# A change to a kernel

A Trainium2 kernel in raw Bass. Each change is traced through the code before it is run; then its result is given, and at the end why.

## The inputs

From the reference program:

~~~python
D_MODEL = 1024
BATCH = 1
SEQ = 1024
DEPTH = 1
D_MIX = 1024
HEAD_DIM = 64
BLOCK = 128
A_HEADS = 8
A_KV_HEADS = 2
A_REP = A_HEADS // A_KV_HEADS
A_WIDTH = A_HEADS * HEAD_DIM
WINDOW = 128
B_HEADS = 8
B_NOPE = 64
B_ROPE = 32
B_V = 64
B_WIDTH = B_HEADS * B_V
Q_LORA = 384
KV_LORA = 256
ROPE_BASE = 10000.0
EPS = 1e-6
IN_SIZES = (
    A_WIDTH,
    A_KV_HEADS * HEAD_DIM,
    A_KV_HEADS * HEAD_DIM,
    A_WIDTH,
    Q_LORA,
    KV_LORA,
    B_ROPE,
    B_WIDTH,
)
IN_COLS = int(sum(IN_SIZES))
kernel_name = "hymba_swa_sink_alibi_mla_encoder"
_drawn_inputs = setup_inputs
def setup_inputs(seed: int = 0) -> dict:
    key = jax.random.key(seed)
    ks = jax.random.split(key, 12)
    f32 = jnp.float32
    x = jax.random.normal(ks[0], (BATCH, SEQ, D_MODEL), f32)
    norm_mix = 1.0 + 0.01 * jax.random.normal(ks[1], (DEPTH, D_MODEL), f32)
    w_in = jax.random.normal(ks[2], (DEPTH, D_MODEL, IN_COLS), f32) * D_MODEL ** -0.5
    attn_sink = 0.5 * jax.random.normal(ks[3], (DEPTH, A_HEADS), f32)
    q_a_norm = 1.0 + 0.01 * jax.random.normal(ks[4], (DEPTH, Q_LORA), f32)
    w_uq = jax.random.normal(ks[5], (DEPTH, Q_LORA, B_HEADS * (B_NOPE + B_ROPE)), f32) * Q_LORA ** -0.5
    kv_a_norm = 1.0 + 0.01 * jax.random.normal(ks[6], (DEPTH, KV_LORA), f32)
    w_ukv = jax.random.normal(ks[7], (DEPTH, KV_LORA, B_HEADS * (B_NOPE + B_V)), f32) * KV_LORA ** -0.5
    w_out = jax.random.normal(ks[8], (DEPTH, D_MIX, D_MODEL), f32) * D_MIX ** -0.5
    final_norm = 1.0 + 0.01 * jax.random.normal(ks[9], (D_MODEL,), f32)
    return {"x": x, "norm_mix": norm_mix, "w_in": w_in, "attn_sink": attn_sink,
            "q_a_norm": q_a_norm, "w_uq": w_uq, "kv_a_norm": kv_a_norm, "w_ukv": w_ukv,
            "w_out": w_out, "final_norm": final_norm}
def setup_inputs(seed=0):
    import zlib
    import numpy as np
    out = dict(_drawn_inputs(seed))
    spreads = {}
    factors = {'norm_mix': 8.0, 'attn_sink': 8.0, 'q_a_norm': 8.0, 'kv_a_norm': 8.0, 'final_norm': 5.694}
    for name, (base, spread) in spreads.items():
        noise = np.random.default_rng([zlib.crc32(name.encode()), seed]).standard_normal(out[name].shape)
        drawn = base * np.exp(spread * noise) if base else spread * noise
        out[name] = __import__('jax').numpy.asarray(drawn.astype(out[name].dtype))
    for name, factor in factors.items():
        out[name] = (out[name] * factor).astype(out[name].dtype)
    return out
~~~

## The kernel

This version passes the check below. Parts that the changes do not touch are left out, as marked.

~~~python
from contextlib import ExitStack
import numpy as np
import concourse.bass as bass
from concourse import mybir
F32 = mybir.dt.float32
F32R = mybir.dt.float32r
ALU = mybir.AluOpType
ACT = mybir.ActivationFunctionType
AX = mybir.AxisListType
P = 128
SEQ = 1024
D = 1024
NT = SEQ // P
KT = D // P
HALF = 512
HEADS = 8
HD = 64
GROUPS = 2
REP = HEADS // GROUPS
ROPE = 32
HR = ROPE // 2
QK = HD + ROPE
QL = 384
KVL = 256
QLT = QL // P
KVLT = KVL // P
LT = QLT + KVLT
A_SCALE = HD ** -0.5
B_SCALE = QK ** -0.5
EPS = 1e-6
MASKED = 1e30
QA, KA, VA, GA, CQ = 0, 512, 640, 768, 1280
CKV = CQ + QL
KR = CKV + KVL
GB = KR + ROPE
NA = P + QL
NW = NA + KVL + ROPE
BASE = 16512
POOL_R = 3
SLOPE = [2.0 ** -(h + 1) for h in range(HEADS)]
def f(ap):
    return ap.bitcast(F32)
def encoder(nc, x, norm_mix, w_in, attn_sink, q_a_norm, w_uq, kv_a_norm, w_ukv, w_out, final_norm,
            rope_nat, rope_q, dist, out):
    q_scr = nc.dram_tensor("q_nope_scratch", [HEADS * HD, SEQ], F32, kind="Internal").ap()
    qr_scr = nc.dram_tensor("q_rope_scratch", [2, P, SEQ], F32, kind="Internal").ap()
    k_scr = nc.dram_tensor("k_nope_scratch", [HEADS * HD, SEQ], F32, kind="Internal").ap()
    kr_scr = nc.dram_tensor("k_rope_scratch", [ROPE, SEQ], F32, kind="Internal").ap()
    t_scr = nc.dram_tensor("t_scratch", [2, 4, HALF, HALF], F32, kind="Internal").ap()
    v_scr = nc.dram_tensor("v_scratch", [SEQ, HEADS * HD], F32, kind="Internal").ap()
    with ExitStack() as ctx:
        def sem(name):
            return ctx.enter_context(nc.semaphore(name))
        def at(name, kb, shape, dt=F32):
            return nc.alloc_sbuf_tensor_at(name, shape, dt, offset=BASE + int(kb * 1024))
# ... lines 56 to 101 left out
        Y = at("Y", 165, [P, KT, SEQ])
# ... lines 103 to 120 left out
        def operand(name, kbs):
            return [at(f"{name}{k}", kb, [P, HALF], F32R) for k, kb in enumerate(kbs)]
        SETS = [
# ... lines 124 to 133 left out
        sq_o = [at(f"sq_o{i}", kb, [P, HALF]) for i, kb in enumerate((113, 205))]
        g_fin = at("g_fin", 201, [P, D])
        oss = stat[:, 36:40]
        ssq, var, rms, rstd = (stat[:, 8 * i:8 * i + 8] for i in range(4))
        sq_b = stat[:, 48:49]
        lss, lvar, lrms, lrstd = (stat[:, 32 + 2 * i:34 + 2 * i] for i in range(4))
        def w_col(kind, u):
            c = 48 + 24 * (u % 2) + 4 * kind
            return stat[:, c:c + 4]
        nm_b, sum_b, r_b = stat[:, 40:44], stat[:, 44:48], stat[:, 32:36]
        ps = ctx.enter_context(nc.psum_tensor("ps", [P, 8, HALF], F32))
        s_id = sem("ident_ready")
        s_gmix, s_glat, s_rnat, s_rq, s_sink, s_dist, s_gfin = (
            sem(n) for n in ("g_mix_in", "g_lat_in", "rope_nat_in", "rope_q_in", "sink_in", "dist_in",
                             "g_fin_in"))
# ... lines 149 to 187 left out
        s_pp, s_acc = sem("product_done"), sem("accumulated")
        s_xa = [sem(f"x_again{i}") for i in range(4)]
        s_oadd, s_oss, s_ogain, s_ovar, s_orms, s_orstd, s_on0, s_on1 = (sem(n) for n in (
            "out_added", "out_ssq", "out_gained", "out_var", "out_rms", "out_rstd", "out_half0", "out_half1"))
        s_out = [sem(f"out_stored{i}") for i in range(2)]
        UP = []
        for half in range(2):
# ... lines 195 to 197 left out
        UP_BANK = (6, 7, 2, 3, 4, 5, 0, 1)
        BY_DVE = ("r", "v")
        UP_LAST = [max(j for j in range(len(UP)) if UP_BANK[j % 8] == b) for b in (6, 7)]
        N_Q = 1 + max(j for j, job in enumerate(UP) if job[0] in ("q", "r"))
        def wait_up_copied(eng, j):
            dve = UP[j][0] in BY_DVE
            n = sum(1 for k in UP[:j + 1] if (k[0] in BY_DVE) == dve)
            if UP[j][0] == "r" and UP[j][1] == 0:
                n += 1
            eng.wait_ge(s_upd if dve else s_upa, n)
        def wait_all_stored(eng):
            for i in range(4):
                eng.wait_ge(s_st[i], 16 * len(range(i, len(UP), 4)))
        M_COLS = [KA] + [QA + P * i for i in range(4)] + [GA + P * i for i in range(4)] \
            + [GB + P * i for i in range(4)]
        NM = len(M_COLS)
        N_WIN_JOB = 2 * (NM - 5)
        def beside(s):
            if s == 0:
                return N_WIN_JOB, range(KT)
            return N_WIN_JOB + (s + 1) // 2, range(4 * ((s + 1) % 2), 4 * ((s + 1) % 2) + 4)
        def g_bank(g):
            return 6 + g % 2 if g < N_WIN_JOB else 6
        def w_keys(u):
            n = u // GROUPS
            return range(max(n - 1, 0), min(n + 2, NT))
        W_UNITS = NT * GROUPS
        W_FIRST = [sum(len(w_keys(v)) for v in range(u)) for u in range(W_UNITS + 1)]
        A11, A21, A12, A22 = ([Y[:, r + k, c:c + HALF] for k in range(4)]
                              for r, c in ((0, 0), (0, HALF), (4, 0), (4, HALF)))
        B11, B21, B22 = ([w[:, k, c:c + HALF] for k in range(4)]
                         for w, c in ((wo_raw, 0), (wo_raw2, 0), (wo_raw2, HALF)))
        S3 = [s3_t[:, k, :] for k in range(4)]
        S1, S2, S4 = A21, A11, A11
        P1, P7, P6, P4, P5, P3, P2 = range(7)
        SET_OF = (0, 1, 2, 0, 1, 2, 0)
        T_OF = {P7: 3, P6: 2, P4: 4, P5: 1}
        WT_POOL, WT_PARTS = (2, 3, 5, 6), (3, 6, 9, 11)
        def wait_product(eng, i):
            eng.wait_ge(s_pp, 4 * (i + 1))
        def acc(t, c):
            if t < 4:
                return acc_a[:, 0, t, :] if c == 0 else acc_b[:, 0, t, :]
            return acc_a[:, 1, t - 4, :] if c == 1 else acc_b[:, 1, t - 4, :]
        OUT_ORDER = (4, 5, 6, 7, 0, 1, 2, 3)
        def first_half(t):
            return 0 if t >= 4 else 1
        B_UNITS = HEADS * NT
        B_GROUPS = B_UNITS // 4
        def nat_banks(t):
            return 2 + 2 * (t % 3), 3 + 2 * (t % 3)
        block = ctx.enter_context(nc.Block())
        @block.sync
        def _(sp):
            def load_x(t):
                if t >= 2:
                    sp.wait_ge(s_xn, 2 * (t - 1))
                sp.dma_start(x_in[:, t % 2, :], x[t * P:(t + 1) * P, :]).then_inc(s_x[t % 2], 16)
            def load_wn(k):
                if k >= 3:
                    sp.wait_ge(s_wnr, 2 * (k - 2))
                rows = w_in[k * P:(k + 1) * P, :]
                sp.dma_start(wn_raw[:, k % 3, P:NW], rows[:, CQ:GB]).then_inc(s_wn[k % 3], 16)
                sp.dma_start(wn_raw[:, k % 3, 0:P], rows[:, VA:VA + P]).then_inc(s_wn[k % 3], 16)
# ... lines 262 to 289 left out
            def load_w(m):
                if m >= 2:
                    sp.wait_ge(s_wr, m - 1)
                elif m == 0:
                    sp.wait_ge(s_uq, 1)
                sp.dma_start(w_raw[:, m % 2, :, :],
                             w_in[:, M_COLS[m]:M_COLS[m] + P].rearrange("(k p) c -> p k c", p=P)) \
                    .then_inc(s_w[m % 2], 16)
# ... lines 298 to 315 left out
            def load_wt(k):
                if k == 0:
                    sp.wait_ge(s_up, len(UP))
                else:
                    sp.wait_ge(s_wts, 4 * k)
                for i in range(2):
                    sp.dma_start(wt_raw[:, i, :], w_out[(4 * i + k) * P:(4 * i + k + 1) * P, :]).then_inc(s_wti, 16)
            def store_wt(k):
                for i in range(4):
                    dst = t_scr[:, i, k * P:(k + 1) * P, :]
                    sp.wait_ge(s_wth, 4 * k + i + 1)
                    sp.dma_start(dst[0], f(wt_hi[:, i, :])).then_inc(s_wto[i], 16)
                    sp.wait_ge(s_wtl, 4 * k + i + 1)
                    sp.dma_start(dst[1], f(wt_lo[:, i, :])).then_inc(s_wto[i], 16)
# ... lines 330 to 349 left out
            def load_qk(h):
                if h >= 2:
                    sp.wait_ge(s_sp, 2 * (h - 1))
                elif h == 1:
                    sp.wait_ge(s_h0l, 2)
                sp.dma_start(q_raw[0:HD, :], q_scr[h * HD:(h + 1) * HD, :]).then_inc(s_qki, 16)
                for i in range(2):
                    sp.dma_start(q_raw[HD + i * HR:HD + (i + 1) * HR, :],
                                 qr_scr[i, h * HR:(h + 1) * HR, :]).then_inc(s_qki, 16)
                sp.dma_start(k_raw[0:HD, :], k_scr[h * HD:(h + 1) * HD, :]).then_inc(s_qki, 16)
# ... lines 360 to 366 left out
            for k in range(4):
                sp.dma_start(wo_raw[:, k, :], w_out[k * P:(k + 1) * P, 0:HALF]).then_inc(s_woi[k], 16)
            sp.dma_start(g_fin[:, :], final_norm.partition_broadcast(P)).then_inc(s_gfin, 16)
            sp.wait_ge(s_sp2, HEADS)
            for k in range(4):
                sp.dma_start(wo_raw2[:, k, :], w_out[(4 + k) * P:(5 + k) * P, :]).then_inc(s_woi2, 16)
            def load_again(i, tile, th, c):
                src = x[th * HALF:(th + 1) * HALF, c * HALF:(c + 1) * HALF]
                sp.dma_start(tile, src.rearrange("(t p) c -> p t c", p=P)).then_inc(s_xa[i], 16)
            def load_parts(i, part):
                t = T_OF[i]
                for k in range(4):
                    dst = f(SETS[SET_OF[i]][2 + part][k][:, :])
                    sp.dma_start(dst, t_scr[part, t - 1, k * P:(k + 1) * P, :]).then_inc(s_tin[t], 16)
# ... lines 381 to 409 left out
        def _(pool):
            def split(raw, hi, lo, done_hi, n_hi, done):
                nc.gpsimd.tensor_scalar(hi, raw, 1.0, 1.0, ALU.mult, ALU.mult).then_inc(done_hi, 1)
                pool.wait_ge(done_hi, n_hi)
                last = nc.gpsimd.tensor_tensor(lo, raw, f(hi), ALU.subtract)
                if done is not None:
                    last.then_inc(done, 1)
                return last
# ... lines 418 to 456 left out
            def split_w(m):
                pool.wait_ge(s_w[m % 2], 16 * (m // 2 + 1))
                if m < 2:
                    pool.wait_ge(s_up, N_Q)
                else:
                    pool.wait_ge(s_g, 2 * (m - 1))
                split(w_raw[:, m % 2, :, :], w_hi[:, m % 2, :, :], w_lo[:, m % 2, :, :], s_wh, m + 1, s_wr)
            def probs_w(u):
                pool.wait_ge(s_wrd, u + 1)
                w = len(w_keys(u)) * P
                for r in range(POOL_R):
                    nc.gpsimd.tensor_scalar(p_w[:, u % 2, r, 0:w], p_w[:, u % 2, r, 0:w], w_col(5, u)[:, r:r + 1],
                                            0.5, ALU.mult, ALU.mult).then_inc(s_wp, 1)
            def gate_w(u):
                n, g = u // GROUPS, u % GROUPS
                if g == 0:
                    pool.wait_ge(s_ge, N_WIN_JOB)
                else:
                    pool.wait_ge(s_ge, N_WIN_JOB + 1 + (n >= NT // 2))
                pool.wait_ge(s_wo, u + 1)
                y = Y[:, 2 * g:2 * g + 2, n * P:(n + 1) * P]
                nc.gpsimd.tensor_tensor(y, y, o_w[:, u % 2, :, :], ALU.mult).then_inc(s_wy, 1)
            def sums_wt(k):
                pool.wait_ge(s_wti, 32 * (k + 1))
# ... lines 481 to 484 left out
                t1, t2, t3, t4 = (wt_sum[:, i, :] for i in range(4))
                nc.gpsimd.tensor_tensor(t1, b12, b11, ALU.subtract).then_inc(s_wts, 1)
                nc.gpsimd.tensor_tensor(t3, b22, b12, ALU.subtract).then_inc(s_wts, 1)
                pool.wait_ge(s_wts, 4 * k + 1)
                nc.gpsimd.tensor_tensor(t2, b22, t1, ALU.subtract).then_inc(s_wts, 1)
                pool.wait_ge(s_wts, 4 * k + 3)
                nc.gpsimd.tensor_tensor(t4, b21, t2, ALU.subtract).then_inc(s_wts, 1)
            for m in range(NM - 3):
                split_w(m)
# ... lines 494 to 506 left out
            def split_piece(h, i):
                hp = h % 2
                if i in (0, 3):
# ... lines 510 to 514 left out
                    nc.gpsimd.tensor_scalar(hi[:, hp, :], raw[:, :], 1.0, 1.0, ALU.mult,
                                            ALU.mult).then_inc(s_sph, 1)
                elif i < 6:
                    raw, hi, lo = (q_raw, q_hi, q_lo) if i < 3 else (k_raw, k_hi, k_lo)
# ... lines 519 to 531 left out
            def probs_b(U):
                pool.wait_ge(s_br, U + 1)
                nc.gpsimd.tensor_scalar(p_b[:, (U + 1) % 4, :], p_b[:, (U + 1) % 4, :], r_b[:, U % 4:U % 4 + 1], 0.5,
                                        ALU.mult, ALU.mult).then_inc(s_bp, 1)
            def gate_b(j, c):
                pool.wait_ge(s_bo, 4 * j + c + 3)
                if j == 0 and c == 0:
                    pool.wait_ge(s_ge, 2 * NM)
                y = Y[:, 4 + j, c * HALF:(c + 1) * HALF]
                nc.gpsimd.tensor_tensor(y, y, o_b[:, c, :], ALU.mult).then_inc(s_by, 1)
            def first_b_hi(k):
                pool.wait_ge(s_woi[k], 16)
                nc.gpsimd.tensor_scalar(SETS[0][2][k][:, :], B11[k], 1.0, 1.0, ALU.mult, ALU.mult).then_inc(s_bh1, 1)
            def first_b_lo(k):
                pool.wait_ge(s_bh1, k + 1)
                nc.gpsimd.tensor_tensor(SETS[0][3][k][:, :], B11[k], f(SETS[0][2][k][:, :]), ALU.subtract)
            def first_a_lo(k):
                pool.wait_ge(s_ah, k + 1)
                nc.gpsimd.tensor_tensor(SETS[0][1][k][:, :], A11[k], f(SETS[0][0][k][:, :]),
                                        ALU.subtract).then_inc(s_al1, 1)
            def b_lo(i, k, raw, n):
                hi, lo = SETS[SET_OF[i]][2][k], SETS[SET_OF[i]][3][k]
                pool.wait_ge(s_bh, n + k + 1)
                nc.gpsimd.tensor_tensor(lo[:, :], raw[k], f(hi[:, :]), ALU.subtract).then_inc(s_bl, 1)
            for U in range(B_UNITS + 8):
                if U < B_UNITS:
# ... lines 558 to 560 left out
                G = (U - 10) // 4
                if U >= 10 and (U - 10) % 4 == 0 and G % 4 >= 2:
                    gate_b(G // 4, G % 2)
                V = U - (B_UNITS - NT)
                if V == 0:
                    pool.wait_ge(s_bs, B_UNITS - NT)
                if V in (0, 1):
                    first_b_hi(2 * V)
                    first_b_hi(2 * V + 1)
                if 2 <= V < 6:
                    first_b_lo(V - 2)
                if 6 <= V < 10:
                    first_a_lo((2, 0, 1, 3)[V - 6])
            pool.wait_ge(s_woi2, 64)
            wait_product(pool, P6)
            for k in range(4):
                b_lo(P3, k, B22, 0)
            wait_product(pool, P4)
            for k in range(4):
                b_lo(P2, k, B21, 4)
        @block.scalar
        def _(act):
            def h_hi(t):
                for a in range(2):
                    act.wait_ge(s_xT, 2 * t + a + 1)
                    nc.scalar.activation(hT_hi[:, 4 * a:4 * a + 4, t * P:(t + 1) * P],
                                         ps[:, a, :].rearrange("p (k c) -> p k c", c=P),
                                         ACT.Copy).then_inc(s_hhi, 1)
            act.wait_ge(s_id, 2)
            nc.scalar.activation(oss[:, 0:1], ident[:, 0:1], ACT.Sqrt)
            def square_x(t):
                act.wait_ge(s_x[t % 2], 16 * (t // 2 + 1))
                if t >= 2:
                    act.wait_ge(s_xT, 2 * (t - 1))
                if t == 0:
                    nc.scalar.activation(x_n[:, 0, 0:HALF], x_in[:, 0, 0:HALF], ACT.Square, scale=D ** -0.5,
                                         accum_out=ssq[:, 0:1]).then_inc(s_ssq, 1)
                else:
                    nc.scalar.activation(x_n[:, t % 2, :], x_in[:, t % 2, :], ACT.Square,
                                         accum_out=ssq[:, t:t + 1]).then_inc(s_ssq, 1)
                act.wait_ge(s_var, t + 1)
                nc.scalar.activation(rms[:, t:t + 1], var[:, t:t + 1], ACT.Sqrt).then_inc(s_rms, 1)
            def wn_hi_k(k):
                act.wait_ge(s_wn[k % 3], 32 * (k // 3 + 1))
                nc.scalar.activation(wn_hi[:, k, :], wn_raw[:, k % 3, :], ACT.Copy).then_inc(s_wnh, 1)
            def keep_g(a):
                act.wait_ge(s_xn, a + 3)
                nc.scalar.activation(g_mix[:, a * HALF:(a + 1) * HALF], ps[:, 6 + a, :],
                                     ACT.Copy).then_inc(s_gmix, 1)
            def lat_hi(t):
                act.wait_ge(s_lT, t + 1)
                nc.scalar.activation(latT_hi[:, 0:4, t * P:(t + 1) * P],
                                     ps[:, 0, :].rearrange("p (k c) -> p k c", c=P), ACT.Copy)
                nc.scalar.activation(latT_hi[:, 4, t * P:(t + 1) * P], ps[:, 1, 0:P],
                                     ACT.Copy).then_inc(s_lhi, 1)
            def lat_stats(t):
# ... lines 617 to 622 left out
                nc.scalar.activation(lat[:, t % 2, 0:QL], ps[:, a, P:NA], ACT.Square,
                                     accum_out=lss[:, 0:1]).then_inc(s_va, 1)
                act.wait_ge(s_pB, t + 1)
                nc.scalar.activation(kr_n[:, t, :], ps[:, b, KVL:KVL + ROPE], ACT.Copy)
                nc.scalar.activation(lat[:, t % 2, QL:QL + KVL], ps[:, b, 0:KVL], ACT.Square,
                                     accum_out=lss[:, 1:2]).then_inc(s_lss, 1)
                if t >= 2:
                    lat_hi(t - 2)
                act.wait_ge(s_lvar, t + 1)
                nc.scalar.activation(lrms, lvar, ACT.Sqrt).then_inc(s_lrms, 1)
            square_x(0)
            wn_hi_k(0)
# ... lines 635 to 663 left out
            for j, (kind, t, h) in enumerate(UP):
# ... lines 665 to 670 left out
                if kind == "q":
                    nc.scalar.activation(stage[:, j % 4, :], ps[:, UP_BANK[j % 8], :], ACT.Copy,
                                         scale=B_SCALE).then_inc(s_upa, 1)
                else:
                    nc.scalar.activation(stage[0:n, j % 4, :], ps[0:n, UP_BANK[j % 8], :],
# ... lines 676 to 693 left out
            def exp_w(u, r):
                w = len(w_keys(u)) * P
                act.wait_ge(s_wm, REP * u + r + 1)
                p = p_w[:, u % 2, r, 0:w]
                nc.scalar.activation(p, p, ACT.Exp, bias=w_col(0, u)[:, r:r + 1], scale=-1.0,
                                     accum_out=w_col(3, u)[:, r:r + 1])
            def exp_sink_w(u):
                act.wait_ge(s_wnm, u + 1)
                nc.scalar.activation(w_col(4, u), w_col(2, u), ACT.Exp).then_inc(s_we, 1)
            def pT_w_hi(c):
                act.wait_ge(s_wT, c + 1)
                if c >= 2:
                    act.wait_ge(s_wpv, c - 1)
                nc.scalar.activation(pT_wh[:, c % 2, :], ps[:, 4 + c % 2, :], ACT.Copy).then_inc(s_wTh, 1)
            def o_w_lo(u):
                act.wait_ge(s_wpv, W_FIRST[u + 1])
                if u >= 1:
                    act.wait_ge(s_wo, u)
                nc.scalar.activation(ol_w[:, :], ps[HD:P, 7, :], ACT.Copy).then_inc(s_wol, 1)
            def hi_wt(k):
                act.wait_ge(s_wts, 4 * (k + 1))
                for i in range(4):
                    if k >= 1:
                        act.wait_ge(s_wto[i], 32 * k)
                    nc.scalar.activation(wt_hi[:, i, :], wt_sum[:, i, :], ACT.Copy).then_inc(s_wth, 1)
# ... lines 719 to 722 left out
            def head0_hi():
                act.wait_ge(s_qki, 64)
                act.wait_ge(s_krl, 16)
                act.wait_ge(s_ws, REP * W_UNITS)
                nc.scalar.activation(k_hi[:, 0, :], k_raw[:, :], ACT.Copy).then_inc(s_h0, 1)
                nc.scalar.activation(q_hi[:, 0, :], q_raw[:, :], ACT.Copy).then_inc(s_h0, 1)
# ... lines 729 to 750 left out
            def exp_b(U):
                act.wait_ge(s_bm, U + 1)
                if U >= 4:
                    act.wait_ge(s_bT, 2 * (U - 3))
                b = 2 * (U % 2)
                nc.scalar.activation(p_b[:, (U + 1) % 4, :], ps[:, b:b + 2, :].rearrange("p b c -> p (b c)"), ACT.Exp,
                                     bias=nm_b[:, U % 4:U % 4 + 1],
                                     accum_out=sum_b[:, U % 4:U % 4 + 1]).then_inc(s_be, 1)
            def pT_b_hi(U, a):
                act.wait_ge(s_bT, 2 * U + a + 1)
                G = U // 4
                if U % 4 == 0 and a == 0 and G >= 2:
                    act.wait_ge(s_bpv, G - 1)
                nc.scalar.activation(pT_hi[:, G % 2, 4 * a:4 * a + 4, U % 4 * P:(U % 4 + 1) * P],
                                     ps[:, 4 + a, :].rearrange("p (k c) -> p k c", c=P),
                                     ACT.Copy).then_inc(s_bTh, 1)
            def o_b_lo(G):
                act.wait_ge(s_bpv, G + 1)
                if G >= 1:
                    act.wait_ge(s_bo, G)
                nc.scalar.activation(ol_b[:, :], ps[HD:P, 6 + G % 2, :], ACT.Copy).then_inc(s_bol, 1)
            def a_hi(i, k, raw):
                nc.scalar.activation(SETS[SET_OF[i]][0][k][:, :], raw[k], ACT.Copy).then_inc(s_ah, 1)
            def b_hi(i, k, raw):
                nc.scalar.activation(SETS[SET_OF[i]][2][k][:, :], raw[k], ACT.Copy).then_inc(s_bh, 1)
# ... lines 776 to 805 left out
                a_hi(P4, k, A22)
            wait_product(act, P7)
            for k in range(4):
                a_hi(P5, k, S1)
            wait_product(act, P6)
            for k in range(4):
                act.wait_ge(s_S4, k + 1)
                a_hi(P3, k, S4)
            act.wait_ge(s_woi2, 64)
            for k in range(4):
                b_hi(P3, k, B22)
            wait_product(act, P4)
            for k in range(4):
                a_hi(P2, k, A12)
            for k in range(4):
                b_hi(P2, k, B21)
            for i, t in enumerate(OUT_ORDER):
                c = first_half(t)
                for half in range(2):
                    act.wait_ge(s_oadd, 2 * i + half + 1)
                    if i >= 2:
                        act.wait_ge(s_ovar, i - 1)
                    n = 2 * (i % 2) + half
                    nc.scalar.activation(sq_o[half][:, :], acc(t, c ^ half), ACT.Square, scale=D ** -0.5,
                                         accum_out=oss[:, n:n + 1]).then_inc(s_oss, 1)
                act.wait_ge(s_ovar, i + 1)
                nc.scalar.activation(rms[:, i:i + 1], var[:, i:i + 1], ACT.Sqrt).then_inc(s_orms, 1)
                act.wait_ge(s_ogain, i + 1)
                act.wait_ge(s_orstd, i + 1)
                nc.scalar.activation(acc(t, c), acc(t, c), ACT.Copy, scale=rstd[:, i:i + 1]).then_inc(s_on0, 1)
        @block.vector
        def _(dve):
            chain = [0]
            def link(ins):
                chain[0] += 1
                ins.then_inc(s_chain, 1)
                dve.wait_ge(s_chain, chain[0])
            def h_lo(t):
                for a in range(2):
                    dve.wait_ge(s_hhi, 2 * t + a + 1)
                    nc.vector.tensor_tensor(hT_lo[:, 4 * a:4 * a + 4, t * P:(t + 1) * P],
                                            ps[:, a, :].rearrange("p (k c) -> p k c", c=P),
                                            f(hT_hi[:, 4 * a:4 * a + 4, t * P:(t + 1) * P]),
                                            ALU.subtract).then_inc(s_hT, 1)
            def norm_x(t):
                if t == 0:
# ... lines 852 to 855 left out
                    dve.wait_ge(s_ssq, 1)
                    nc.vector.tensor_tensor(var[:, 0:1], ssq[:, 0:1], sq_b, ALU.add).then_inc(s_var, 1)
                else:
                    dve.wait_ge(s_ssq, t + 1)
                    nc.vector.tensor_scalar(var[:, t:t + 1], ssq[:, t:t + 1], 1.0 / D, EPS, ALU.mult,
                                            ALU.add).then_inc(s_var, 1)
                dve.wait_ge(s_rms, t + 1)
                link(nc.vector.reciprocal(rstd[:, t:t + 1], rms[:, t:t + 1]))
                for a in range(2):
# ... lines 865 to 871 left out
                    nc.vector.scalar_tensor_tensor(out=x_n[:, t % 2, cols], in0=x_in[:, t % 2, cols],
                                                   scalar=rstd[:, t:t + 1], in1=gain, op0=ALU.mult,
                                                   op1=ALU.mult).then_inc(s_xn, 1)
            def lat_lo(t):
                dve.wait_ge(s_lhi, t + 1)
                cols = slice(t * P, (t + 1) * P)
                nc.vector.tensor_tensor(latT_lo[:, 0:4, cols], ps[:, 0, :].rearrange("p (k c) -> p k c", c=P),
                                        f(latT_hi[:, 0:4, cols]), ALU.subtract)
                nc.vector.tensor_tensor(latT_lo[:, 4, cols], ps[:, 1, 0:P], f(latT_hi[:, 4, cols]),
                                        ALU.subtract).then_inc(s_latT, 1)
            def lat_norm(t):
# ... lines 883 to 890 left out
                nc.vector.tensor_scalar(lvar[:, 1:2], lss[:, 1:2], 1.0 / KVL, EPS, ALU.mult,
                                        ALU.add).then_inc(s_lvar, 1)
                if t >= 2:
                    lat_lo(t - 2)
# ... lines 895 to 899 left out
                nc.vector.scalar_tensor_tensor(out=lat[:, t % 2, QL:QL + KVL], in0=ps[:, b, 0:KVL],
                                               scalar=lrstd[:, 1:2], in1=g_lat[:, QL:QL + KVL],
                                               op0=ALU.mult, op1=ALU.mult).then_inc(s_lat, 1)
            dve.wait_ge(s_gT, 1)
            nc.vector.tensor_copy(g_col[:, :], ps[:, 3, 0:KT]).then_inc(s_gcol, 1)
# ... lines 905 to 923 left out
            nc.vector.tensor_tensor(kr_r[:, :, HR:ROPE], kr_t[:, 2, :, :], kr_t[:, 3, :, :],
                                    ALU.add).then_inc(s_krr, 1)
            dve.wait_ge(s_rq, 16)
            for j, (kind, t, h) in enumerate(UP):
                if kind == "r" and t == 1:
# ... lines 929 to 940 left out
                    nc.vector.tensor_tensor(stage[:, j % 4, :], r_tmp[:, 2, :], r_tmp[:, 3, :],
                                            ALU.add).then_inc(s_upd, 2)
                if kind == "v":
                    dve.wait_ge(s_up, j + 1)
# ... lines 945 to 967 left out
            def max_w(u, r):
                n, g, keys = u // GROUPS, u % GROUPS, w_keys(u)
                c0, w = (keys[0] - (n - 1)) * P, len(keys) * P
                h = REP * g + r
                if u >= 2 and r == 0:
                    dve.wait_ge(s_wT, W_FIRST[u - 1])
                dve.wait_ge(s_ws, REP * u + r + 1)
                nc.vector.tensor_tensor_reduce(out=p_w[:, u % 2, r, 0:w], in0=distb[:, c0:c0 + w],
                                               in1=ps[:, r, 0:w], scale=SLOPE[h],
                                               scalar=nsink[:, h:h + 1], op0=ALU.add, op1=ALU.min,
                                               accum_out=w_col(0, u)[:, r:r + 1]).then_inc(s_wm, 1)
            def sink_w(u):
                g = u % GROUPS
                dve.wait_ge(s_wm, REP * (u + 1))
                nc.vector.tensor_tensor(w_col(2, u), w_col(0, u), nsink[:, REP * g:REP * (g + 1)],
                                        ALU.subtract).then_inc(s_wnm, 1)
            def recip_w(u):
                dve.wait_ge(s_we, u + 1)
                link(nc.vector.tensor_tensor(w_col(4, u), w_col(3, u), w_col(4, u), ALU.add))
                nc.vector.reciprocal(w_col(5, u), w_col(4, u)).then_inc(s_wrd, 1)
            def probs_w(u):
                dve.wait_ge(s_wrd, u + 1)
                w = len(w_keys(u)) * P
                for r in range(POOL_R, REP):
                    last = nc.vector.tensor_scalar(p_w[:, u % 2, r, 0:w], p_w[:, u % 2, r, 0:w],
                                                   w_col(5, u)[:, r:r + 1], 0.5, ALU.mult, ALU.mult)
                last.then_inc(s_wpd, 1)
            def pT_w_lo(c):
                dve.wait_ge(s_wTh, c + 1)
                nc.vector.tensor_tensor(pT_wl[:, c % 2, :], ps[:, 4 + c % 2, :], f(pT_wh[:, c % 2, :]),
                                        ALU.subtract).then_inc(s_wTl, 1)
            def o_w_sum(u):
                dve.wait_ge(s_wol, u + 1)
                if u >= 2:
                    dve.wait_ge(s_wy, u - 1)
                for q in range(2):
                    src = ps[0:HD, 7, :].rearrange("p (a b c) -> p a b c", b=2, c=P)[:, :, q, :]
                    low = ol_w[:, :].rearrange("p (a b c) -> p a b c", b=2, c=P)[:, :, q, :]
                    last = nc.vector.tensor_tensor(o_w[HD * q:HD * (q + 1), u % 2, :, :], src, low, ALU.add)
                last.then_inc(s_wo, 1)
            def lo_wt(k):
                for i in range(4):
                    if k >= 1:
                        dve.wait_ge(s_wto[i], 32 * k)
                    dve.wait_ge(s_wth, 4 * k + i + 1)
                    nc.vector.tensor_tensor(wt_lo[:, i, :], wt_sum[:, i, :], f(wt_hi[:, i, :]),
                                            ALU.subtract).then_inc(s_wtl, 1)
# ... lines 1015 to 1021 left out
            def head0_lo():
                dve.wait_ge(s_h0, 2)
                nc.vector.tensor_tensor(q_lo[:, 0, :], q_raw[:, :], f(q_hi[:, 0, :]), ALU.subtract).then_inc(s_h0l, 1)
# ... lines 1025 to 1052 left out
            def max_b(U):
                dve.wait_ge(s_bs, U + 1)
                b = 2 * (U % 2)
                nc.vector.tensor_reduce(nm_b[:, U % 4:U % 4 + 1], ps[:, b:b + 2, :].rearrange("p b c -> p (b c)"),
                                        AX.X, ALU.max, negate=True).then_inc(s_bm, 1)
            def recip_b(U):
                dve.wait_ge(s_be, U + 1)
                nc.vector.reciprocal(r_b[:, U % 4:U % 4 + 1], sum_b[:, U % 4:U % 4 + 1]).then_inc(s_br, 1)
            def pT_b_lo(U, a):
                dve.wait_ge(s_bTh, 2 * U + a + 1)
                at_ = (slice(None), U // 4 % 2, slice(4 * a, 4 * a + 4), slice(U % 4 * P, (U % 4 + 1) * P))
                nc.vector.tensor_tensor(pT_lo[at_], ps[:, 4 + a, :].rearrange("p (k c) -> p k c", c=P),
                                        f(pT_hi[at_]), ALU.subtract).then_inc(s_bTl, 1)
            def o_b_sum(G):
                q = HD * (G // 2 % 2)
                dve.wait_ge(s_bol, G + 1)
                if G % 4 < 2 and G >= 4:
                    dve.wait_ge(s_by, 2 * (G // 4 - 1) + G % 2 + 1)
                nc.vector.tensor_tensor(o_b[q:q + HD, G % 2, :], ps[0:HD, 6 + G % 2, :], ol_b[:, :],
                                        ALU.add).then_inc(s_bo, 1)
            def a_lo(i, k, raw):
                hi, lo = SETS[SET_OF[i]][0][k], SETS[SET_OF[i]][1][k]
                dve.wait_ge(s_ah, 4 * i + k + 1)
                nc.vector.tensor_tensor(lo[:, :], raw[k], f(hi[:, :]), ALU.subtract).then_inc(s_al, 1)
# ... lines 1077 to 1098 left out
            def add_to(t, c, bank):
                return nc.vector.tensor_tensor(acc(t, c), ps[:, bank, :], acc(t, c), ALU.add)
            for k in range(4):
                dve.wait_ge(s_by, 2 * (k + 1))
                dve.wait_ge(s_S3, 4)
                nc.vector.tensor_tensor(S1[k], A21[k], A22[k], ALU.add).then_inc(s_S1, 1)
            dve.wait_ge(s_al1, 4)
            for k in range(4):
# ... lines 1107 to 1109 left out
            for t in range(4):
                dve.wait_ge(s_pp, 4 * P1 + t + 1)
                add_to(t, 0, t).then_inc(s_acc, 1)
            for k in range(4):
                a_lo(P6, k, S2)
            dve.wait_ge(s_xa[1], 16)
            for t in range(4):
                dve.wait_ge(s_pp, 4 * P7 + t + 1)
                add_to(4 + t, 1, 4 + t).then_inc(s_acc, 1)
            for k in range(4):
# ... lines 1120 to 1128 left out
            for t in range(4):
                dve.wait_ge(s_pp, 4 * P6 + t + 1)
                add_to(t, 1, t)
                add_to(4 + t, 0, t)
# ... lines 1133 to 1135 left out
            for k in range(4):
                a_lo(P2, k, A12)
            dve.wait_ge(s_gfin, 16)
            def add_out(i, half):
                t = OUT_ORDER[i]
                c, u = first_half(t) ^ half, t % 4
                if t >= 4:
                    dve.wait_ge(s_pp, 4 * (P4, P5)[half] + u + 1)
                    add_to(t, c, (4 + u, u)[half]).then_inc(s_oadd, 1)
                else:
                    dve.wait_ge(s_pp, 4 * P3 + 2 * u + half + 1)
                    add_to(t, c, (u, 4 + u)[half]).then_inc(s_oadd, 1)
            def norm_out(i):
                t = OUT_ORDER[i]
                c = first_half(t)
                near, far = (slice(a * HALF, (a + 1) * HALF) for a in (c, 1 - c))
                dve.wait_ge(s_oss, 2 * i + 2)
                nc.vector.tensor_scalar(var[:, i:i + 1], oss[:, 2 * (i % 2):2 * (i % 2) + 1],
                                        oss[:, 2 * (i % 2) + 1:2 * (i % 2) + 2], EPS, ALU.add,
                                        ALU.add).then_inc(s_ovar, 1)
                nc.vector.tensor_tensor(acc(t, c), acc(t, c), g_fin[:, near], ALU.mult).then_inc(s_ogain, 1)
                dve.wait_ge(s_orms, i + 1)
                nc.vector.reciprocal(rstd[:, i:i + 1], rms[:, i:i + 1]).then_inc(s_orstd, 1)
                dve.wait_ge(s_orstd, i + 1)
                nc.vector.scalar_tensor_tensor(out=acc(t, 1 - c), in0=acc(t, 1 - c), scalar=rstd[:, i:i + 1],
                                               in1=g_fin[:, far], op0=ALU.mult, op1=ALU.mult).then_inc(s_on1, 1)
            dve.wait_ge(s_acc, 12)
            for i in range(NT):
                add_out(i, 0)
                if i >= 1:
                    norm_out(i - 1)
                add_out(i, 1)
            norm_out(NT - 1)
        @block.tensor
        def _(pe):
            def three(o, a_hi, a_lo, b_hi, b_lo, first, last, goes_on=False):
                nc.tensor.matmul(o, a_hi, b_hi, start=first, stop=False, skip_group_check=goes_on)
                nc.tensor.matmul(o, a_hi, b_lo, start=False, stop=False, skip_group_check=goes_on)
                return nc.tensor.matmul(o, a_lo, b_hi, start=False, stop=last, skip_group_check=goes_on)
            def turn_x(t):
                for a in range(2):
                    pe.wait_ge(s_xn, 2 * t + a + 1)
                    if t >= 1:
                        pe.wait_ge(s_hT, 2 * t - 1 + a)
                    for k in range(4):
                        c = 4 * a + k
                        last = nc.tensor.transpose(ps[:, a, k * P:(k + 1) * P], x_n[:, t % 2, c * P:(c + 1) * P],
                                                   ident[:, :])
                    last.then_inc(s_xT, 1)
            def natural(t, c, ks):
                w0, w1 = ((0, NA), (NA, NW))[c]
                toks = slice(t * P, (t + 1) * P)
# ... lines 1188 to 1198 left out
            def turn_lat(t):
                pe.wait_ge(s_lat, t + 1)
                if t == 0:
                    pe.wait_ge(s_hT, 2 * NT)
                else:
                    pe.wait_ge(s_latT, t)
                for k in range(LT):
                    last = nc.tensor.transpose(ps[:, k // 4, k % 4 * P:(k % 4 + 1) * P],
                                               lat[:, t % 2, k * P:(k + 1) * P], ident[:, :])
                last.then_inc(s_lT, 1)
            def both(t, ks):
                for k in ks:
                    for c in range(2):
                        natural(t, c, range(k, k + 1))
            def spin(n):
                for _ in range(n):
                    nc.tensor.transpose(ps[:, 4, 0:P], ident[:, :], ident[:, :])
# ... lines 1216 to 1257 left out
            for j, (kind, t, h) in enumerate(UP):
# ... lines 1259 to 1294 left out
                last.then_inc(s_up, 1)
            def gated(g, ks):
                m, cols = g // 2, slice(g % 2 * HALF, (g % 2 + 1) * HALF)
                if ks[0] == 0:
# ... lines 1299 to 1308 left out
            def scores_w(u):
                n, g, keys = u // GROUPS, u % GROUPS, w_keys(u)
                k0, w = keys[0] * P, len(keys) * P
                if u == 0:
                    wait_up_copied(pe, len(UP) - 1)
                for r in range(REP):
                    if u >= 1:
                        pe.wait_ge(s_wm, REP * (u - 1) + r + 1)
                    q = q_st[:, REP * g + r, n * P:(n + 1) * P]
                    nc.tensor.matmul(ps[:, r, 0:w], q, k_hi2[:, g, k0:k0 + w], start=True, stop=False)
                    nc.tensor.matmul(ps[:, r, 0:w], q, k_lo2[:, g, k0:k0 + w], start=False,
                                     stop=True).then_inc(s_ws, 1)
            def turn_w(u, i):
                c = W_FIRST[u] + i
                if i == 0:
                    pe.wait_ge(s_wp, POOL_R * (u + 1))
                    pe.wait_ge(s_wpd, u + 1)
                if c >= 2:
                    pe.wait_ge(s_wTl, c - 1)
                for r in range(REP):
                    last = nc.tensor.transpose(ps[:, 4 + c % 2, r * P:(r + 1) * P],
                                               p_w[:, u % 2, r, i * P:(i + 1) * P], ident[:, :])
                last.then_inc(s_wT, 1)
            def pv_w(u, i):
                c, keys = W_FIRST[u] + i, w_keys(u)
                if i == 0:
                    pe.wait_ge(s_wo, u) if u else pe.wait_ge(s_ge, N_WIN_JOB)
                pe.wait_ge(s_wTl, c + 1)
                v = vA[:, keys[i], u % GROUPS, :]
                nc.tensor.matmul(ps[:, 7, :], v, pT_wh[:, c % 2, :], start=(i == 0), stop=False)
                nc.tensor.matmul(ps[:, 7, :], v, pT_wl[:, c % 2, :], start=False,
                                 stop=(i == len(keys) - 1)).then_inc(s_wpv, 1)
# ... lines 1341 to 1382 left out
            def turn_b(U):
                pe.wait_ge(s_bp, U + 1)
                for a in range(2):
                    if U >= 1:
                        pe.wait_ge(s_bTl, 2 * (U - 1) + a + 1)
                    else:
                        pe.wait_ge(s_wTl, W_FIRST[W_UNITS])
                    for k in range(4):
                        last = nc.tensor.transpose(ps[:, 4 + a, k * P:(k + 1) * P],
                                                   p_b[:, (U + 1) % 4, (4 * a + k) * P:(4 * a + k + 1) * P], ident[:, :])
                    last.then_inc(s_bT, 1)
            def pv_b(G, part):
                hp = G // 2 % 2
                if part == 0:
                    pe.wait_ge(s_sp2, G // 2 + 1)
                    pe.wait_ge(s_bTl, 8 * (G + 1))
                    if G >= 2:
                        pe.wait_ge(s_bo, G - 1)
                    else:
                        pe.wait_ge(s_wo, W_UNITS)
                        pe.wait_ge(s_ge, 2 * NM)
                for k in (2 * part, 2 * part + 1):
                    o = ps[:, 6 + G % 2, :]
                    nc.tensor.matmul(o, vB[:, hp, k, :], pT_hi[:, G % 2, k, :], start=(k == 0), stop=False)
                    last = nc.tensor.matmul(o, vB[:, hp, k, :], pT_lo[:, G % 2, k, :], start=False,
                                            stop=(k == NT - 1))
                if part == 3:
                    last.then_inc(s_bpv, 1)
            def product(i, ks, tiles, bank0, first):
                ah, al, bh, bl = SETS[SET_OF[i]]
                for k in ks:
                    pe.wait_ge(s_ah, 4 * i + k + 1)
                    if i == P1:
                        pe.wait_ge(s_bh1, k + 1)
                        pe.wait_ge(s_al1, 4 if k == 3 else 3)
                    else:
                        pe.wait_ge(s_al, 4 * (i - 1) + k + 1)
                        if i in T_OF:
                            pe.wait_ge(s_tin[T_OF[i]], 128)
                        else:
                            pe.wait_ge(s_bh, 4 * (i - P3) + k + 1)
                            pe.wait_ge(s_bl, 4 * (i - P3) + k + 1)
                    for t in tiles:
                        cols = slice(t * P, (t + 1) * P)
                        last = three(ps[:, bank0 + t, :], ah[k][:, cols], al[k][:, cols], bh[k][:, :], bl[k][:, :],
                                     first and k == 0, k == 3, not first)
                        if k == 3:
                            last.then_inc(s_pp, 1)
            for U in range(B_UNITS + 6):
                if 2 <= U < B_UNITS:
                    scores_b(U)
                if 2 <= U < B_UNITS + 2:
                    turn_b(U - 2)
                if U >= 6:
                    pv_b((U - 6) // 4, (U - 6) % 4)
                if U == B_UNITS + 1:
                    pe.wait_ge(s_be, B_UNITS)
                    product(P1, range(1), range(4), 0, True)
            product(P1, range(1, 4), range(4), 0, True)
            pe.wait_ge(s_bTl, 2 * B_UNITS)
            pe.wait_ge(s_bo, B_GROUPS)
            product(P7, range(4), range(4), 4, True)
            for t in range(4):
                pe.wait_ge(s_acc, t + 1)
                product(P6, range(4), (t,), 0, False)
            for t in range(4):
                pe.wait_ge(s_acc, 4 + t + 1)
                product(P4, range(4), (t,), 4, False)
            for t in range(4):
                pe.wait_ge(s_acc, 8 + t + 1)
                product(P5, range(4), (t,), 0, True)
            for t in range(4):
                pe.wait_ge(s_oadd, 2 * t + 2)
                product(P3, range(4), (t,), 0, False)
                pe.wait_ge(s_oadd, 2 * t + 1)
                product(P2, range(4), (t,), 4, True)
def _constants():
    pos = np.arange(SEQ, dtype=np.float32)
    inv = np.float32(10000.0) ** (-np.arange(0, ROPE, 2, dtype=np.float32) / np.float32(ROPE))
    ang = pos[:, None] * inv[None, :]
    cs = np.stack([np.cos(ang), np.sin(ang)]).astype(np.float32)
    nat = cs.reshape(2, NT, P, HR).transpose(2, 0, 1, 3)
    q = np.tile(cs.transpose(0, 2, 1), (1, HEADS, 1)).transpose(1, 0, 2)
    q = q.astype(np.float64) * B_SCALE
    away = np.abs(np.arange(P)[:, None] - np.arange(3 * P)[None, :] + P)
    dist = np.where(away <= P, away.astype(np.float32), np.float32(MASKED))
    return {"rope_nat": nat.astype(np.float32), "rope_q": q.astype(np.float32),
            "dist": dist.astype(np.float32)}
_INS = ["x", "norm_mix", "w_in", "attn_sink", "q_a_norm", "w_uq", "kv_a_norm", "w_ukv", "w_out", "final_norm"]
def kernel(**inputs):
    import concourse.bacc as _bacc
    from concourse.bass_utils import run_bass_kernel_spmd as _run
    nc = _bacc.Bacc("TRN2", target_bir_lowering=False, num_devices=1)
    arrays, args = {}, {}
# ... lines 1477 to 1483 left out
    for name, a in arrays.items():
        args[name] = nc.dram_tensor(name, a.shape, mybir.dt.from_np(a.dtype), kind="ExternalInput").ap()
    out = nc.dram_tensor("out", (SEQ, D), F32, kind="ExternalOutput").ap()
# ... lines 1487 to 1490 left out
~~~

## The check

Each version is built for the chip and then run in the instruction-level simulator with its race detector on. The run must end, and the outputs must be finite and agree with the reference within bounds. A version can fail by a data race, a semaphore race, a deadlock, NaN or inf, wrong values, a read of memory that it has not written, or a refusal by the build. The simulator fills memory that was never written with NaN and refuses most reads of bytes that still belong to an earlier tile.

## Change 1, to the kernel above

~~~diff
--- before.py
+++ after.py
@@ -240,6 +240,7 @@
                 return acc_a[:, 0, t, :] if c == 0 else acc_b[:, 0, t, :]
             return acc_a[:, 1, t - 4, :] if c == 1 else acc_b[:, 1, t - 4, :]
         OUT_ORDER = (4, 5, 6, 7, 0, 1, 2, 3)
+        QUARTERS = (slice(0, HALF // 2), slice(HALF // 2, HALF))
         def first_half(t):
             return 0 if t >= 4 else 1
         B_UNITS = HEADS * NT
@@ -578,6 +579,13 @@
             wait_product(pool, P4)
             for k in range(4):
                 b_lo(P2, k, B21, 4)
+            pool.wait_ge(s_gfin, 16)
+            pool.wait_ge(s_oss, 2 * NT - 1)
+            pool.wait_ge(s_ogain, NT - 1)
+            nc.gpsimd.tensor_tensor(acc(3, 1), acc(3, 1), g_fin[:, HALF:D], ALU.mult).then_inc(s_ogain, 1)
+            pool.wait_ge(s_oss, 2 * NT)
+            far = acc(3, 0)[:, QUARTERS[0]]
+            nc.gpsimd.tensor_tensor(far, far, g_fin[:, QUARTERS[0]], ALU.mult).then_inc(s_ogain, 1)
         @block.scalar
         def _(act):
             def h_hi(t):
@@ -821,15 +829,24 @@
                 b_hi(P2, k, B21)
             for i, t in enumerate(OUT_ORDER):
                 c = first_half(t)
-                for half in range(2):
+                for half in range(2 if i < NT - 1 else 1):
                     act.wait_ge(s_oadd, 2 * i + half + 1)
                     if i >= 2:
                         act.wait_ge(s_ovar, i - 1)
                     n = 2 * (i % 2) + half
                     nc.scalar.activation(sq_o[half][:, :], acc(t, c ^ half), ACT.Square, scale=D ** -0.5,
                                          accum_out=oss[:, n:n + 1]).then_inc(s_oss, 1)
-                act.wait_ge(s_ovar, i + 1)
-                nc.scalar.activation(rms[:, i:i + 1], var[:, i:i + 1], ACT.Sqrt).then_inc(s_orms, 1)
+                if i == NT - 1:
+                    for q, n in ((0, 3), (1, 0)):
+                        act.wait_ge(s_oadd, 2 * NT + q)
+                        nc.scalar.activation(sq_o[1][:, QUARTERS[q]], acc(t, 1 - c)[:, QUARTERS[q]], ACT.Square,
+                                             scale=D ** -0.5, accum_out=oss[:, n:n + 1]).then_inc(s_oss, 1)
+                    act.wait_ge(s_ovar, NT)
+                    act.wait_ge(s_oss, 2 * NT + 1)
+                    nc.scalar.activation(rms[:, i:i + 1], oss[:, 0:1], ACT.Sqrt, bias=var[:, i:i + 1]).then_inc(s_orms, 1)
+                else:
+                    act.wait_ge(s_ovar, i + 1)
+                    nc.scalar.activation(rms[:, i:i + 1], var[:, i:i + 1], ACT.Sqrt).then_inc(s_orms, 1)
                 act.wait_ge(s_ogain, i + 1)
                 act.wait_ge(s_orstd, i + 1)
                 nc.scalar.activation(acc(t, c), acc(t, c), ACT.Copy, scale=rstd[:, i:i + 1]).then_inc(s_on0, 1)
@@ -1164,8 +1181,22 @@
                 add_out(i, 0)
                 if i >= 1:
                     norm_out(i - 1)
-                add_out(i, 1)
-            norm_out(NT - 1)
+                if i < NT - 1:
+                    add_out(i, 1)
+            far = acc(3, 0)
+            for q, cut in enumerate(QUARTERS):
+                dve.wait_ge(s_pp, 4 * P2 + 4 + q)
+                nc.vector.tensor_tensor(far[:, cut], ps[:, (4, 7)[q], cut], far[:, cut], ALU.add).then_inc(s_oadd, 1)
+            dve.wait_ge(s_oss, 2 * NT)
+            nc.vector.tensor_scalar(var[:, 7:8], oss[:, 2:3], oss[:, 3:4], EPS, ALU.add, ALU.add).then_inc(s_ovar, 1)
+            dve.wait_ge(s_orms, NT)
+            nc.vector.reciprocal(rstd[:, 7:8], rms[:, 7:8]).then_inc(s_orstd, 1)
+            dve.wait_ge(s_orstd, NT)
+            nc.vector.scalar_tensor_tensor(out=far[:, QUARTERS[1]], in0=far[:, QUARTERS[1]], scalar=rstd[:, 7:8],
+                                           in1=g_fin[:, QUARTERS[1]], op0=ALU.mult, op1=ALU.mult)
+            dve.wait_ge(s_ogain, NT + 1)
+            nc.vector.tensor_scalar(far[:, QUARTERS[0]], far[:, QUARTERS[0]], rstd[:, 7:8], None,
+                                    ALU.mult).then_inc(s_on1, 1)
         @block.tensor
         def _(pe):
             def three(o, a_hi, a_lo, b_hi, b_lo, first, last, goes_on=False):
@@ -1408,7 +1439,7 @@
                                             stop=(k == NT - 1))
                 if part == 3:
                     last.then_inc(s_bpv, 1)
-            def product(i, ks, tiles, bank0, first):
+            def product(i, ks, tiles, bank0, first, cut=slice(0, HALF)):
                 ah, al, bh, bl = SETS[SET_OF[i]]
                 for k in ks:
                     pe.wait_ge(s_ah, 4 * i + k + 1)
@@ -1424,7 +1455,7 @@
                             pe.wait_ge(s_bl, 4 * (i - P3) + k + 1)
                     for t in tiles:
                         cols = slice(t * P, (t + 1) * P)
-                        last = three(ps[:, bank0 + t, :], ah[k][:, cols], al[k][:, cols], bh[k][:, :], bl[k][:, :],
+                        last = three(ps[:, bank0 + t, cut], ah[k][:, cols], al[k][:, cols], bh[k][:, cut], bl[k][:, cut],
                                      first and k == 0, k == 3, not first)
                         if k == 3:
                             last.then_inc(s_pp, 1)
@@ -1455,7 +1486,12 @@
                 pe.wait_ge(s_oadd, 2 * t + 2)
                 product(P3, range(4), (t,), 0, False)
                 pe.wait_ge(s_oadd, 2 * t + 1)
-                product(P2, range(4), (t,), 4, True)
+                if t < 3:
+                    product(P2, range(4), (t,), 4, True)
+                else:
+                    pe.wait_ge(s_oadd, 10)
+                    for q, cut in enumerate(QUARTERS):
+                        product(P2, range(4), (t,), (1, 4)[q], True, cut)
 def _constants():
     pos = np.arange(SEQ, dtype=np.float32)
     inv = np.float32(10000.0) ** (-np.arange(0, ROPE, 2, dtype=np.float32) / np.float32(ROPE))
~~~

### Trace

1. The diff, hunk by hunk.
 - `QUARTERS` is added: columns 0:256 and 256:512.
 - Pool tail: waits on `s_gfin`, `s_oss`, `s_ogain`; two in-place gain multiplies, on `acc(3, 1)` and on the first quarter of `acc(3, 0)`, each adding 1 to `s_ogain`.
 - Scalar: at `i == 7` one full square, then two quarter squares into `oss` columns 3 and 0, then a Sqrt with `bias=var[:, 7:8]`.
 - Vector: `add_out(7, 1)` and `norm_out(7)` are replaced by quarter adds from banks 4 and 7, the variance, the reciprocal and two scalings.
 - Tensor: `product` gains `cut`; P2 at t=3 becomes two products, with `bank0` 1 and 4.

2. Does the split P2 land in the banks that Vector reads? `product(P2, range(4), (t,), (1, 4)[q], True, cut)` at t=3 writes `ps[:, bank0 + t, cut]`. That is bank 4, columns 0:256, and then bank 7, columns 256:512. Vector reads `ps[:, (4, 7)[q], cut]` with the same cuts. The moving operand is `bh[k][:, cut]`, so output columns match columns of `acc(3, 0)`. The removed call added bank 7 to `acc(3, 0)`, since `first_half(3) ^ 1` is 0. The values agree.

3. Is bank 4 free? P4 tile 0 was there and then P2 tile 0. The last reader of P2 tile 0 is `add_out(4, 1)`: t=0, `(u, 4 + u)[1]` = 4. Its increment is number 2*4+2 = 10 of `s_oadd`, and the new `pe.wait_ge(s_oadd, 10)` asks for exactly that. Bank 7 last held P4 tile 3, read by `add_out(3, 0)`, increment 7. It is covered by the earlier wait for 8 and by 10.

4. Can that wait for 10 lock? `add_out(4, 1)` needs `s_pp` at 4*5+0+1+1 = 22. P3 tile 0 gives 21 and P2 tile 0 gives 22, both before Tensor reaches t=3. Between them Vector runs `norm_out(3)`, which needs `s_oss` 8 and `s_orms` 4. Scalar supplies these from `s_oadd` 8, and Vector has already posted that. Nothing on this path needs the tile-3 product.

5. Product counts. P3 tile 3 brings `s_pp` to 27; the quarters give 28 and 29. `add_out(7, 0)` waits for 20+6+0+1 = 27. The new waits are `4 * P2 + 4 + q` = 28 and 29. The printed `wait_product` calls stop at P4, so the additional last increment disturbs none of them.

6. Could Tensor and Vector meet in one bank? While bank 4 is being filled, Vector can read banks 1 and 5, 2 and 6, then 3, for i = 5, 6, 7. While bank 7 is being filled, Vector may read bank 4. The PSUM page of the Trainium skill states that different banks run clean together. The same page says the first matmul of a group clears the bits of its own 2 KiB bank only. Each quarter has its own bank, so the second start does not reset the first. `start` is true at k=0 only, and k=1..3 accumulate.

7. `s_oadd` on Vector and Scalar. Seven full iterations give 14, `add_out(7, 0)` gives 15, the quarters give 16 and 17. Scalar waits for 2*7+0+1 = 15, then `2 * NT + q` = 16 and 17. Each wait matches the bytes that it then squares.

8. `s_oss` and the `oss` columns. After i=6 the count is 14. At i=7 the full square writes column 2 (15), quarter 0 writes column 3 (16), quarter 1 writes column 0 (17).
 - Columns 2 and 3 were last read by `norm_out(5)`; Scalar waits `s_ovar` 6 before the first write.
 - Column 0 was last read by `norm_out(6)`, increment 7 of `s_ovar`. Is there a wait for it? At i=6 Scalar executes `act.wait_ge(s_ovar, i + 1)`, which is 7, before it enters i=7. Ordered.
 - `sq_o[1]` is written by Scalar alone; the i=6 write lies behind that same wait, and the two quarters are disjoint.

9. Statistics. Vector waits `s_oss` at 16, when columns 2 and 3 exist, and computes col2 + col3 + EPS into `var[:, 7:8]`, making `s_ovar` 8. Scalar waits `s_ovar` 8 and `s_oss` 17, then computes sqrt(col0 + var). All squares carry `scale=D ** -0.5`, so the sum is the mean over 512+256+256 columns plus EPS. EPS enters once. The wait on Scalar's own `s_oss` 17 answers the stale-accumulator hazard. A per-partition bias pointer is legal for an ACTIVATE, as the ScalarE page says.

10. `s_ogain` has two writers now. Can a wait be met by the wrong increment? Vector posts 7, from `norm_out(0)` to `norm_out(6)`. Pool waits `s_ogain` at `NT - 1` = 7 before its own two, giving 8 and 9. The seventh comes from `norm_out(6)`, run after `add_out(7, 0)`, with no dependence on Pool's own two. Scalar's i=6 wait is 7, its i=7 wait is 8 (Pool's first). Vector waits for 9, which only Pool's second can give. Each value has one source.

11. Pool's data. `acc(3, 1)` is last written by `add_out(7, 0)` and read by Scalar's square; `s_oss` 15 covers both through `s_oadd` 15. Its gain is `g_fin[:, HALF:D]`, the near half for c=1. The far quarter is written by Vector (16 of `s_oadd`) and read by Scalar's square (16 of `s_oss`), and Pool waits for `2 * NT` = 16. Its gain is `g_fin` columns 0:256, the far half's start. `s_gfin` 16 protects the load. All operands are SBUF, so Pool may use them. These writes do not touch the second quarter, which Vector may be adding at the time.

12. Final scalings. Scalar scales `acc(3, 1)` after `s_ogain` 8 and `s_orstd` 8. Vector scales the second quarter by gain and rstd after `s_orms` 8, which lies behind the Scalar square of that quarter. The first quarter waits for `s_ogain` 9 and then takes rstd only, its gain being in already. Each element receives gain once and rstd once.

13. Does `s_on1` at 8 cover both quarters? The scalar_tensor_tensor has no increment; the following tensor_scalar carries it. The PSUM page describes the Vector queue as strict FIFO, and both instructions run on that one engine, so the later increment follows the earlier writes. The store lines are left out; the printed total of `s_on1` remains 8, and of `s_on0` 8, with their meaning unchanged.

14. Operand forms. `tensor_scalar(..., rstd[:, 7:8], None, ALU.mult)` has no second scalar and no second operator; a single-operator form is natural, though no printed call has it. `acc(...)` slices have unit step, and moving operands of 256 columns are within the limit. `QUARTERS` is defined before every engine block, and `far` is local in each.

15. Weighing. No count, bank or byte range was left unordered. The riskiest new access is the first quarter of P2 written into bank 4 over a tile that Vector still has to read, closed by `pe.wait_ge(s_oadd, 10)`. Next is the reuse of `oss[:, 0:1]`, closed by Scalar's i=6 wait on `s_ovar`. The residual doubt is the unseen store lines and the one-operator call. The forecast is that the version passes.

Verdict before the run: it passes the check (chance of passing: 90 in 100).

### Result

The version passed the check.

## Why change 1 passed

A near version failed with a data race:

~~~text
PsumBankConflict: PSUM bank conflict (core 0): DVE READ(ps) and the earlier PE WRITE(ps) both use PSUM bank 7, partitions 0-31, and nothing orders them: the earlier instruction is PE instruction #3267 and engine DVE is only synchronized with PE instructions through #3255.
Prior Instruction I-8275 :  PE Matmult out=[dt.float32@ps_set+3840:[[4096, 128], [1, 256]]] in=[dt.float32r@sa_bh3_125_set+256:[[512, 128], [1, 256]], dt.float32r@sa_al3_121_set+384:[[512, 128], [1, 128]]] start_tensor_calc=False stop_tensor_calc=True tile_size=(128, 128) tile_position=(0, 0)  update:S[product_done]++1
[cut]
~~~

From that version to this one:

~~~diff
--- before.py
+++ after.py
@@ -1187,5 +1187,5 @@
             for q, cut in enumerate(QUARTERS):
                 dve.wait_ge(s_pp, 4 * P2 + 4 + q)
-                nc.vector.tensor_tensor(far[:, cut], ps[:, 7, cut], far[:, cut], ALU.add).then_inc(s_oadd, 1)
+                nc.vector.tensor_tensor(far[:, cut], ps[:, (4, 7)[q], cut], far[:, cut], ALU.add).then_inc(s_oadd, 1)
             dve.wait_ge(s_oss, 2 * NT)
             nc.vector.tensor_scalar(var[:, 7:8], oss[:, 2:3], oss[:, 3:4], EPS, ALU.add, ALU.add).then_inc(s_ovar, 1)
@@ -1490,6 +1490,7 @@
                     product(P2, range(4), (t,), 4, True)
                 else:
-                    for cut in QUARTERS:
-                        product(P2, range(4), (t,), 4, True, cut)
+                    pe.wait_ge(s_oadd, 10)
+                    for q, cut in enumerate(QUARTERS):
+                        product(P2, range(4), (t,), (1, 4)[q], True, cut)
 def _constants():
     pos = np.arange(SEQ, dtype=np.float32)
~~~

The risky place is the last tile. Vector adds its first quarter while Tensor still computes the second. Here the quarters go to `ps[:, bank0 + t, cut]` with `(1, 4)[q]` and t = 3, so to banks 4 and 7, and Vector reads `(4, 7)[q]`. The rule, from the message and the PSUM page of the Trainium skill: two engines on one bank and quadrant need an order, even at disjoint columns.

The near version put both quarters in bank 7. Its message shows this. The write at 3840 is 7*512 + 256, the second quarter, and `product_done` marks its last matmul. Vector is synchronized only through #3255, twelve before #3267, which is one quarter product (4 k times 3 matmuls). So Vector had waited for the first quarter only, and the read is likely its first quarter add, `ps[:, 7, cut]`.

Bank 4 was also in use: P2 tile 0 sat there until `add_out(4, 1)`, increment 2*4 + 2 = 10. `pe.wait_ge(s_oadd, 10)` orders the overwrite after that read; dropping it is not run. Separate banks also keep each quarter's first matmul from clearing the other's bits.

The trace in hindsight. Step 6, with steps 2 and 3, decided it: one bank per quarter, and bank 4 released at 10. Recounted: `s_pp` 27, 28, 29; `s_oadd` 15, 16, 17; `s_oss` 15, 16, 17; `s_ogain` 7, 8, 9. Step 13 rests "the later increment follows the earlier writes" on FIFO order, and that carries it: the increment sits on a later compute instruction of the same engine. The store lines it concerns are left out. The pass settles this for the checker only, not for the chip. It also settles step 14's doubt: the build accepts `tensor_scalar` with `None` and one operator.

To carry over. When one PSUM tile is cut by columns so that Vector can read a part while Tensor computes the rest, check that each part has its own bank, and that Tensor waits for the last reader of any bank it takes over.
